# A change to a kernel

A Trainium2 kernel in Tile. Each change is traced through the code before it is run; then its result is given, and at the end why.

## The inputs

From the reference program:

~~~python
D_MODEL = 1024
BATCH = 1
SEQ = 1024
DEPTH = 2
A_HEAD_DIM = 64
A_Q_HEADS = 8
A_KV_HEADS = 2
WINDOW = 128
ROPE_THETA = 10000.0
B_HEADS = 4
B_HEAD_DIM = 128
B_CONV = 4
B_CHUNK = 64
LRU_WIDTH = D_MODEL
LRU_BLOCKS = 4
LRU_CONV = 4
LRU_C = 8.0
D_FF = 4 * D_MODEL
A_Q_W = A_Q_HEADS * A_HEAD_DIM
A_KV_W = A_KV_HEADS * A_HEAD_DIM
B_W = B_HEADS * B_HEAD_DIM
HYB_SPLITS = (A_Q_W, A_KV_W, A_KV_W, 3 * B_W, B_W, B_HEADS, B_HEADS)
HYB_PROJ = A_Q_W + 2 * A_KV_W + 4 * B_W + 2 * B_HEADS
MIX_W = A_Q_W + B_W
N_HYB = (DEPTH + 1) // 2
N_REC = DEPTH // 2
DN_ALPHA = (2 * DEPTH) ** 0.25
DN_BETA = (8 * DEPTH) ** -0.25
LN_EPS = 1e-5
NORM_EPS = 1e-6
kernel_name = 'hybrid_swa_deltanet_rglru_deepnorm_trunk'
~~~

The reference program's inputs, by name, type and shape:

~~~text
x: float32 [1, 1024, 1024]
hyb_w_in: float32 [1, 1024, 2824]
hyb_sinks: float32 [1, 8]
hyb_conv_w: float32 [1, 4, 1536]
hyb_a_log: float32 [1, 4]
hyb_dt_bias: float32 [1, 4]
hyb_norm_w: float32 [1, 128]
hyb_w_out: float32 [1, 1024, 1024]
rec_w_in: float32 [1, 1024, 2048]
rec_conv_w: float32 [1, 4, 1024]
rec_conv_b: float32 [1, 1024]
rec_w_a: float32 [1, 4, 256, 256]
rec_b_a: float32 [1, 1024]
rec_w_x: float32 [1, 4, 256, 256]
rec_b_x: float32 [1, 1024]
rec_lambda: float32 [1, 1024]
rec_w_out: float32 [1, 1024, 1024]
ln1_g: float32 [2, 1024]
ln1_b: float32 [2, 1024]
mlp_w1: float32 [2, 1024, 4096]
mlp_w2: float32 [2, 4096, 1024]
ln2_g: float32 [2, 1024]
ln2_b: float32 [2, 1024]
~~~

## The kernel

This version passes the check below. Parts that the changes do not touch are left out, as marked.

~~~python
import bisect
from contextlib import ExitStack
import numpy as np
import concourse.bass as bass
from concourse import mybir
from concourse._compat import with_exitstack
F32 = mybir.dt.float32
F32R = mybir.dt.float32r
I32 = mybir.dt.int32
AF = mybir.ActivationFunctionType
ALU = mybir.AluOpType
AX = mybir.AxisListType
PSUM = bass.MemoryType.PSUM
P = 128
D = 1024
T = 1024
CH = 512
NT = CH // P
KT = D // P
ALPHA = 4 ** 0.25
# ... lines 21 to 28 stand in the diff
RSQRT_MAGIC = 1597463007.0
GELU_C = 0.044715
GELU_S = 0.7978845608028654
LEVELS = (2, 4, 8, 16)
SM = dict(sinks=(0, 8), alog=(8, 4), dt=(12, 4), nw=(16, 1), hcw=(17, 48), rcw=(65, 32), rcb=(97, 8),
          rba=(105, 8), rbx=(113, 8), lam=(121, 8))
SM_W = 129
CM = dict(ident=(0, 128), U=(128, 128), M1=(256, 128), amask=(384, 256), blk=(640, 128), nm1=(768, 32), eye=(800, 32))
CM_LVL = 832
CM_W = CM_LVL + len(LEVELS) * 32
BLOCK, UNIT = "block", "unit"
NOSYNC = mybir.DependencyInfo(mybir.DependencyClass.NoSync, mybir.DependencyReason.SCHED_ONLY)
class Op:
    __slots__ = ("key", "t", "c", "end", "lag", "users")
    def __init__(self, key, t, c, lag=0.0):
        self.key, self.t, self.c, self.end, self.lag, self.users = key, t, c, t + c + lag, lag, []
class Clock:
    HOP = dict(V=0.3, S=0.3, G=0.3, P=0.40, D=0.0)
    NS = dict(V=(0.07, 1.04e-3), S=(0.095, 0.83e-3), G=(0.073, 2.25e-3))
    def __init__(self, tc, nc):
        self.tc, self.pe, self.now, self.last = tc, nc.tensor, 0.0, None
        self.queue = dict(V=[], S=[], G=[], D=[])
        self.read, self.written, self.old, self.slots, self.tag, self.first = {}, {}, {}, {}, {}, {}
        self.held = set()
    @staticmethod
    def span(a):
        st, n = a.ap[0]
# ... lines 56 to 60 left out
        return max((o.end for d in (self.read, self.written) for o in d.get(name, {}).values()), default=1e9)
# ... lines 62 to 64 left out
    def tile(self, tag, bufs, t):
        self.tag[t.name] = tag
        s = self.slots.setdefault(tag, [])
        if len(s) >= bufs:
            old = min(s, key=self.touch)
            self.reuse(t, old)
            s.remove(old)
        s.append(t.name)
        return t
    def bank(self, tag, bufs, n=1):
# ... lines 75 to 87 left out
        return max((o.end for o in self.hits((self.written,), aps)), default=0.0) + self.HOP["P"]
# ... lines 89 to 96 left out
        op.t, op.end = t, t + op.c + op.lag
# ... lines 98 to 112 left out
    def issue(self, key, outs, ins, c, t=0.0, lag=0.0, fresh=True):
        src = list(self.hits((self.written,), ins))
# ... lines 115 to 119 left out
        if key != "P":
# ... lines 121 to 124 left out
            for o in src + war:
                o.users.append(op)
        for a in outs:
            if a.name in self.tag:
                self.first[self.tag.pop(a.name)] = self.old[a.name] = op.t
        self.note(op, outs, ins)
        if key == "P":
            self.held.add(outs[0].name)
        else:
            self.held.difference_update(a.name for a in ins)
        return op
    def engine(self, eng, key):
        clk = self
        class Engine:
            def __getattr__(self, op):
                f = getattr(eng, op)
                def call(*a, **k):
                    aps = [x for x in (*a, *k.values()) if isinstance(x, bass.AP)]
                    outs = aps[:1] + ([k["accum_out"]] if "accum_out" in k else [])
                    if op == "tensor_tensor_reduce":
                        outs.append(aps.pop())
# ... lines 146 to 151 stand in the diff
                    c0, c1 = clk.NS[key]
                    if key == "S":
                        c0 += 0.093 * (len(ins) - 1)
                        if AF.Sqrt in a:
                            c0 += 1.3
                    if key == "V" and op == "tensor_copy" and ins[0].space != PSUM:
                        c1 *= 0.5
                    clk.issue(key, outs, ins, c0 + c1 * n)
                    return r
                return call
        return Engine()
    def _pe(self, ins, out, reads, cost, fresh=True):
        if self.last is not None:
            self.tc.add_manual_dep(ins.ins, self.last.ins.name, NOSYNC, reason="order")
# ... lines 166 to 175 stand in the diff
def trunk(ctx: ExitStack, tc, I, out):
# ... lines 177 to 183 stand in the diff
    wpool = ctx.enter_context(tc.tile_pool(name="wpool", bufs=2))
    tpool = ctx.enter_context(tc.tile_pool(name="tpool", bufs=1))
    pmm = ctx.enter_context(tc.tile_pool(name="pmm", bufs=4, space=PSUM))
    pmx = ctx.enter_context(tc.tile_pool(name="pmx", bufs=4, space=PSUM))
    dpool = ctx.enter_context(tc.tile_pool(name="dpool", bufs=1, space=bass.MemoryType.DRAM))
    uid = [0]
    def nm(s):
        uid[0] += 1
        return f"{s}_{uid[0]}"
    rings = dict(RINGS, g=GB)
    spare = {r: [] for r in (*RINGS, "g")}
    def take(r, t):
        rings[r] -= 1
        assert rings[r] >= 0, r
        clk.tag[t.name] = r
        if spare[r]:
            old = min(spare[r], key=clk.touch)
            spare[r].remove(old)
            clk.reuse(t, old)
        return t
# ... lines 204 to 210 stand in the diff
        rings[r] += len(tiles)
        spare[r] += [t.name for t in tiles]
        assert rings[r] <= (GB if r == "g" else RINGS[r])
    def need(r, n=1):
        return wait(lambda: rings[r] >= n)
    def after(t):
        return wait(lambda: clk.now >= t())
    def wait(cond):
        while not cond():
            yield BLOCK
    def mm_ps():
        return clk.tile("mm", 4, pmm.tile([P, 512], F32, tag="mm", name=nm("mm")))
    def mx_ps():
        return clk.tile("mx", 4, pmx.tile([P, 512], F32, tag="mx", name=nm("mx")))
    def v4(a):
        return a.rearrange("p (a b) -> p a b", a=4)
    def bc_last(a, n):
        return a.unsqueeze(2).to_broadcast([P, a.shape[1], n])
    def bc_mid(a, n):
        return a.unsqueeze(1).to_broadcast([P, n, a.shape[1]])
# ... lines 231 to 246 left out
    def softplus(o, x, n):
# ... lines 248 to 250 left out
        S.activation(e, ab, AF.Exp, scale=-1.0)
# ... lines 252 to 256 left out
        for k in (15, 13, 11, 9, 7, 5, 3):
            V.scalar_tensor_tensor(p, p, 1.0 / k, z2, ALU.add, ALU.mult)
        V.scalar_tensor_tensor(p, p, 1.0, z, ALU.add, ALU.mult)
        V.tensor_scalar(ab, x, 0.0, None, ALU.max)
        V.scalar_tensor_tensor(o, p, 2.0, ab, ALU.mult, ALU.add)
    def rsqrt(w, x, t, scale=1.0):
        V.tensor_scalar(w.bitcast(I32), x.bitcast(I32), -0.5, RSQRT_MAGIC, ALU.mult, ALU.add)
        c = 1.0
        for _ in range(3):
            if x.shape[1] == 1:
# ... lines 267 to 269 left out
                V.tensor_tensor(t, t, x, ALU.mult)
            V.scalar_tensor_tensor(w, t, 3.0 * c * c, w, ALU.subtract, ALU.mult)
            c = -2.0 * c * c * c
        V.tensor_scalar(w, w, scale / c, None, ALU.mult)
    nlam = kc[:, 44:52]
    V.tensor_scalar(nlam, W["lam"], -1.0, None, ALU.mult)
    softplus(rcs, nlam, 8)
# ... lines 277 to 305 stand in the diff
        def _g(self, hl, q):
            if (hl, q) not in self.g:
                self.g[hl, q] = gran(F32R)
            return self.g[hl, q].rearrange("p (k t) -> p k t", k=4)
        def claim(self):
            for q in range(2):
                for hl in "hl":
                    self._g(hl, q)
        def free(self, qs=(0, 1)):
            for q in qs:
                for hl in "hl":
                    free("g", self.g.pop((hl, q)))
# ... lines 318 to 324 left out
    def split_ps(h, l, ps):
        S.copy(h, ps)
        V.tensor_tensor(l, ps, h, ALU.subtract)
    def load_xT(c, x, k2):
        if c == 0:
            st = [ts("t") for _ in range(2)]
            for j in range(2):
# ... lines 332 to 346 stand in the diff
            mm3(ps, wh[b][:, c * P:(c + 1) * P], wl[b][:, c * P:(c + 1) * P], x.h(k), x.l(k), k == 0, k == KT - 1)
            if k < KT - 1:
                yield
        return ps
    def proj_tm(srcs, x, n, nk=KT, pre=None):
        ps = [mm_ps() for _ in range(NT)]
        for k2, src in enumerate(srcs):
            if pre is not None:
                pre(k2)
            wh, wl = wblock(src, 2 * n)
            for j in range(2):
                k = 2 * k2 + j
                for t in range(NT):
                    a, b = t * P, (t + 1) * P
                    mm3(ps[t][:, :n], x.h(k, a, b), x.l(k, a, b), wh[j], wl[j], k == 0, k == nk - 1)
# ... lines 362 to 364 left out
    def load_gb(which, r):
        g = [ts(r) for _ in range(4)]
# ... lines 367 to 370 left out
    def ytile(yg, n):
        return yg[n // 2][:, (n % 2) * 1024:(n % 2 + 1) * 1024]
    def ln_stats():
        return cpool.tile([P, NT, 12], F32, tag="lns", name=nm("lns"), bufs=2)
    def layernorm(yg, ls, which, r, yT, res, each=None):
# ... lines 376 to 386 left out
        def norm(n, i):
# ... lines 388 to 397 left out
            if each is not None:
                each(n, i, a)
        if yT is None:
            for n in range(NT):
                yield from wait(lambda: res.get("n", NT) > n)
# ... lines 403 to 406 left out
        else:
            coef(0, NT)
            norm(0, 0)
            for j, (n, i) in enumerate(halves):
                if j + 1 < len(halves):
                    norm(*halves[j + 1])
                yield at(ytile(yg, n)[:, i * 512:(i + 1) * 512])
                ps = mx_ps()
                for k in range(4):
                    f = (4 * i + k) * P
                    PE.transpose(ps[:, k * P:(k + 1) * P], ytile(yg, n)[:, f:f + P], ident)
# ... lines 418 to 489 stand in the diff
        for half in range(2):
            ps = yield from proj_tm([w[half * 4 + i] for i in range(4)], oT, 512)
            for n in range(NT):
                y = ytile(yg, n)[:, half * 512:(half + 1) * 512]
                V.scalar_tensor_tensor(y, y, ALPHA, ps[n], ALU.mult, ALU.add)
                V.bn_stats(ls[:, n, 6 * half:6 * half + 6], y)
            if half == 1:
                oT.free()
            yield UNIT
    angles = dict()
    att = dict(kT=None, v=None)
    def q_proj(c, x, st, oT):
        ps = yield from proj_tm([I["hin_q"][i] for i in range(4)], x, 512)
        st["q"] = [oT.quad(0, n) for n in range(NT)]
        for n in range(NT):
            split_ps(*st["q"][n], v4(ps[n]))
        yield UNIT
    def kv_proj(c, x, st, oT, pre):
        ps = yield from proj_tm([I["hin_kv"][i] for i in range(4)], x, 264, pre=pre)
        st["ba"] = cpool.tile([P, NT, 8], F32, tag="ba", name=nm("ba"), bufs=2)
        st["k"] = []
        st["v"] = []
        for n in range(NT):
            kr = cpool.tile([P, P], F32, tag="kraw", name=nm("kraw"), bufs=5)
# ... lines 514 to 543 left out
        ps = mx_ps()
# ... lines 545 to 547 left out
        ps = mx_ps()
# ... lines 549 to 555 left out
    def attn_block(c, n, st, oT, tl, o):
        vr = st["v"][n]
        yield from wait(lambda: "ok" in o)
# ... lines 559 to 599 left out
        for i, (_, vv) in enumerate(keys):
# ... lines 601 to 614 left out
    def delta_scalars(c, st):
        t = cpool.tile([P, 5, 4, NT], F32, tag="dsc", name=nm("dsc"), bufs=2)
        bl = st["ba"][:, :, 0:4].rearrange("p n h -> p h n")
        al = st["ba"][:, :, 4:8].rearrange("p n h -> p h n")
        beta, g, eG, et, el = (t[:, i] for i in range(5))
        S.activation(beta, bl, AF.Tanh, scale=0.5)
# ... lines 621 to 626 left out
        ps = mx_ps()
# ... lines 628 to 637 left out
    def conv4(raw, y, tmp, wt, bias=None):
# ... lines 639 to 646 left out
    def head_front(c, h, x, d, r):
        for j, name in enumerate("kqv"):
            yield from need(r, 1)
            yield from need("f", 2)
            raw, y, u = tl("f"), ts("f"), ts(r)
# ... lines 652 to 669 left out
        ps = yield from proj_fm(I["hin_fm"][h * 4 + 3], x)
        S.activation(z, ps, AF.Tanh, scale=0.5)
# ... lines 672 to 677 left out
    def head_mid(c, h, st, d, oT, r):
        yield from wait(lambda: "sc" in st)
# ... lines 680 to 683 left out
        sh, bb, sso, v2, rs = (sc[:, 24 + 4 * i:28 + 4 * i] for i in range(5))
# ... lines 685 to 704 left out
        ps = mx_ps()
        PE.matmul(ps, M1, E, start=True, stop=True)
        S.activation(E, ps, AF.Exp)
        yield from need(r, 2)
        QK, X = ts(r), ts(r)
# ... lines 710 to 724 left out
        ps = mx_ps()
# ... lines 726 to 753 left out
        ps = mx_ps()
# ... lines 755 to 763 left out
        ps = mx_ps()
# ... lines 765 to 773 left out
        ps = mx_ps()
# ... lines 775 to 778 left out
        ps = mx_ps()
# ... lines 780 to 783 left out
        ps = mx_ps()
# ... lines 785 to 791 left out
        for n in range(NT):
            a = slice(n * P, (n + 1) * P)
            first = c == 0 and n == 0
            R = sv[:, a]
# ... lines 796 to 824 left out
        V.tensor_scalar(v2, v2, 1.0 / (128.0 * 128.0), EPS, ALU.mult, ALU.add)
        rsqrt(rs, v2, tmp[:, 0:4], scale=0.5 * 128.0 ** -0.5)
        V.tensor_tensor(rs, rs, rq, ALU.mult)
        V.tensor_tensor(v4(O), v4(O), bc_last(rs, P), ALU.mult)
        yield from wait(lambda: "z" in d)
        yield at(O)
        ps = mx_ps()
        for n in range(NT):
            a = slice(n * P, (n + 1) * P)
            PE.transpose(ps[:, a], O[:, a], ident)
        z = TT
        G.tensor_tensor(z, oT.h(4 + h), oT.l(4 + h), ALU.add)
        V.scalar_tensor_tensor(z, ps, W["nw"], z, ALU.mult, ALU.mult)
        S.copy(oT.h(4 + h), z)
        V.tensor_tensor(oT.l(4 + h), z, oT.h(4 + h), ALU.subtract)
        free(r, E, XC)
        st["t"] = at(oT.l(4 + h))
        yield lambda: 0.0
# ... lines 843 to 856 stand in the diff
            else:
                G.tensor_copy(raw[:, 0:3], rhalo[:, i, :])
            S.copy(raw[:, 3:515], ps)
            if c == 0:
                G.tensor_copy(rhalo[:, i, :], raw[:, 512:515])
            wt = lambda k: W["rcw"][:, i * 4 + k:i * 4 + k + 1]
            conv4(raw, y, tmp, wt, W["rcb"][:, i:i + 1])
            S.copy(h, y)
            V.tensor_tensor(l, y, h, ALU.subtract)
            free("f", raw, tmp)
            xc.append(y)
            xch.append(h)
            xcl.append(l)
            t1 = at(l)
            yield UNIT
# ... lines 872 to 879 stand in the diff
            S.activation(g2, g2, AF.Tanh, scale=GELU_C * GELU_S)
            V.scalar_tensor_tensor(g2, g2, 1.0, ps, ALU.add, ALU.mult)
            gate.append(g2)
            yield UNIT
# ... lines 884 to 892 stand in the diff
        for j in range(2):
            i = 2 * b + j
            gp = []
            for g in range(2):
                ps = mx_ps()
                for k in range(2):
                    mm3(ps, whv[g][:, k, j * P:(j + 1) * P], wlv[g][:, k, j * P:(j + 1) * P], xch[k], xcl[k],
                        k == 0, k == 1)
# ... lines 901 to 908 stand in the diff
            S.activation(a, r, AF.Exp, bias=rcs[:, i:i + 1], scale=rcs[:, i:i + 1])
            last = S.activation(r, r, AF.Tanh, bias=rcn[:, i:i + 1], scale=rcn[:, i:i + 1])
            S.activation(w, a, AF.Square)
            V.scalar_tensor_tensor(r, w, 1.0, r, ALU.add, ALU.mult)
            V.scalar_tensor_tensor(iv, iv, 1.0, xc[j], ALU.add, ALU.mult)
        for j in range(2):
            r, a, iv, w = reg[j]
            sq = S.activation(w, r, AF.Sqrt, scale=0.25)
            if j == 0:
                tc.add_manual_dep(sq.ins, last.ins.name, NOSYNC, reason="one table switch")
        for j in range(2):
            i = 2 * b + j
            r, a, iv, w = reg[j]
            V.tensor_tensor(iv, iv, w, ALU.mult)
            hh = r
            init = 0.0 if c == 0 else rlast[:, i:i + 1]
            V.tensor_tensor_scan(hh, a, iv, init, ALU.mult, ALU.add)
            if c == 0:
                G.tensor_copy(rlast[:, i:i + 1], hh[:, 511:512])
            g2 = gate[j]
            V.scalar_tensor_tensor(g2, g2, 0.5, hh, ALU.mult, ALU.mult)
# ... lines 930 to 936 stand in the diff
    def spawn(g, t=0.0):
        mixers.append([lambda: t, g])
    def slots(n):
        slot["g"] = [gran() for _ in range(n // 4)]
        return [g[:, i * 512:(i + 1) * 512] for g in slot["g"] for i in range(4)]
    y2 = [dpool.tile([CH, D], F32, name=f"y2_{c}", tag=f"y2_{c}") for c in range(2)]
    st = [dict(), dict()]
    slot = dict(tl=None)
    def attn_preps(c, st, o):
        yield from wait(lambda: c == 0 or sts[0].get("att") == 4)
        angles["t"] = clk.tile("angles", 1, cpool.tile([P, 256], F32, tag="angles", name=nm("angles")))
        DA.dma_start(angles["t"], I["angles"][c])
        for n in range(NT):
            yield from wait(lambda: st.get("att", 0) >= n - 1)
            yield from attn_prep(c, n, st, slot["tl"], o[n])
    def attention(c, st, oT, o):
        for n in range(NT):
            yield from attn_block(c, n, st, oT, slot["tl"], o[n])
            st["att"] = n + 1
        if c == 1:
            free("g", *slot["g"])
    def load_x(c, x):
        yield from need("g", 4)
        x.claim()
        for k2 in range(KT // 2):
            load_xT(c, x, k2)
            t = clk.now + 7.0
            yield lambda: t
        st[c]["x"] = True
    def hybrid(c, x, oT, st, rs):
        d = [dict() for _ in range(4)]
        if c == 0:
# ... lines 969 to 974 stand in the diff
            yield from wait(lambda: sts[0].get("att", 0) >= 2)
            yield from kv_proj(c, x, st, oT, None)
        spawn(delta_scalars(c, st))
        def q():
            yield from need("g", 2)
            yield from q_proj(c, x, st, oT)
            o = [dict() for _ in range(NT)]
            spawn(attention(c, st, oT, o))
            spawn(attn_preps(c, st, o))
# ... lines 984 to 986 left out
        for h in range(4):
            if h or par:
                yield from head_front(c, h, x, d[h], rs[h % len(rs)])
            if not par and h:
                if h == 1:
                    yield from wait(lambda: "ln0" in sts[0])
                    yield from need("g", 2)
                yield from head_z(h - 1, x, oT, d[h - 1])
            yield from wait(lambda: h - st.get("scan", 0) < len(rs))
            spawn(head_mid(c, h, st, d[h], oT, rs[h % len(rs)]))
            if h == 1 and par:
                yield from q()
                yield from need("g", 2)
                yield from head_z(0, x, oT, d[0])
                yield from head_z(1, x, oT, d[1])
                spawn(load_x(1, xTs[1]))
        if par:
            yield from head_z(2, x, oT, d[2])
# ... lines 1005 to 1018 stand in the diff
        spawn(layernorm(s["yg"], ls, which, r, s["yT"], f))
        yield from wait(lambda: "done" in f)
    def mlp_ln(layer, c, s, r, last):
        ls = ln_stats()
        f = dict()
        s["x"] = None if last else ActT()
        def each(n, i, a):
            if last:
                DS.dma_start(out[c * CH + n * P:c * CH + (n + 1) * P, i * 512:(i + 1) * 512], a)
            elif i:
                DA.dma_start(y2[c][n * P:(n + 1) * P, :], ytile(s["yg"], n))
            if n % 2 and i:
                free("g", s["yg"][n // 2])
# ... lines 1032 to 1042 stand in the diff
    xTs = [ActT(), ActT()]
    def stream(c):
        s = dict(ln0=st[c])
# ... lines 1046 to 1071 stand in the diff
    streams = {c: stream(c) for c in range(2)}
    cur = shy = None
    idle = 0
    while streams or mixers:
        m = next((m for m in mixers if m[0]() + MARGIN <= clk.now), None) if clk.bank("mx", 4) <= clk.now else None
        if m is not None:
            r = next(m[1], "end")
            if r == "end":
                mixers.remove(m)
                idle = 0
            elif r is BLOCK:
                m[0] = lambda t=clk.now + 0.3 - MARGIN: t
# ... lines 1084 to 1089 left out
        for c in ([cur] if cur is not None else sorted(streams, key=lambda c: (c == shy, phase[c], c))):
            r = next(streams[c], "end")
# ... lines 1092 to 1106 left out
        clk.now = max(clk.now + 0.1, min([m[0]() + MARGIN for m in mixers], default=0.0))
# ... lines 1108 to 1110 left out
def _tm(w, width):
    k, n = w.shape
    return np.ascontiguousarray(
        w.reshape(k // 256, 2, P, n // width, width).transpose(3, 0, 2, 1, 4).reshape(-1, P, 2 * width))
def _layout(inputs):
    a = {k: np.asarray(v) for k, v in inputs.items()}
    r = {}
    x = a["x"][0]
    r["x"] = np.ascontiguousarray(x)
    r["xT"] = np.ascontiguousarray(x.T.reshape(KT, P, T).transpose(1, 0, 2))
    w = a["hyb_w_in"][0]
    qc = np.array([(kv * 4 + g) * 64 + d for g in range(4) for kv in range(2) for d in range(64)])
    r["hin_q"] = _tm(w[:, qc], 512)
    r["hin_kv"] = _tm(np.concatenate([w[:, 512:768], w[:, 2816:2824]], axis=1), 264)
    qkv = w[:, 768:2304]
    cols, taps = [], []
    for h in range(4):
        for off in (512, 0, 1024):
            cols.append(768 + off + h * P + np.arange(P))
            taps.append(off + h * P + np.arange(P))
        cols.append(2304 + h * P + np.arange(P))
    r["hin_fm"] = _fm(w[:, np.concatenate(cols)])
    wo = a["hyb_w_out"][0]
# ... lines 1134 to 1141 stand in the diff
        cols += [2 * b * P + np.arange(256), 1024 + 2 * b * P + np.arange(256)]
    r["rin"] = _fm(wi[:, np.concatenate(cols)])
    rg = np.stack([a["rec_w_a"][0], a["rec_w_x"][0]], axis=1).reshape(4, 2, 2, P, 256)
    r["rg"] = np.ascontiguousarray(rg.transpose(0, 3, 1, 2, 4).reshape(4, P, 1024))
    r["rout"] = _tm(a["rec_w_out"][0], 512)
    r["ln"] = np.ascontiguousarray(np.stack([a["ln1_g"][0], a["ln1_b"][0], a["ln2_g"][0], a["ln2_b"][0],
                                             a["ln1_g"][1], a["ln1_b"][1], a["ln2_g"][1], a["ln2_b"][1]]))
    sm = np.zeros((P, SM_W), np.float32)
# ... lines 1150 to 1152 left out
    put("sinks", np.broadcast_to(a["hyb_sinks"][0].reshape(2, 4).T.reshape(1, 8), (P, 8)))
    put("alog", np.broadcast_to(a["hyb_a_log"][0][None], (P, 4)))
    put("dt", np.broadcast_to(a["hyb_dt_bias"][0][None], (P, 4)))
    put("nw", a["hyb_norm_w"][0][:, None])
    put("hcw", a["hyb_conv_w"][0][:, np.concatenate(taps)].reshape(4, 12, P).transpose(2, 1, 0).reshape(P, 48))
    put("rcw", a["rec_conv_w"][0].reshape(4, 8, P).transpose(2, 1, 0).reshape(P, 32))
    for n, k in (("rcb", "rec_conv_b"), ("rba", "rec_b_a"), ("rbx", "rec_b_x"), ("lam", "rec_lambda")):
        put(n, a[k][0].reshape(8, P).T)
# ... lines 1161 to 1164 left out
def _consts():
# ... lines 1166 to 1174 left out
    put("amask", np.concatenate([np.where(k > q, 0.0, NEG), np.where(k <= q, 0.0, NEG)], axis=1))
    put("blk", q // 32 == k // 32)
    r, c32 = (i % 32)[:, None], np.arange(32)[None, :]
    put("eye", r == c32)
    put("nm1", np.where((r % 2 == 0) & (c32 == r + 1), -1.0, 0.0))
    for j, b in enumerate(LEVELS):
# ... lines 1181 to 1183 left out
def _angles():
    half = 32
    f = np.float32
    inv = f(10000.0) ** (-np.arange(half, dtype=f) / f(half))
    ang = np.arange(T, dtype=f)[:, None] * inv[None, :].astype(f)
    cs = np.stack([np.cos(ang).astype(f), np.sin(ang).astype(f)]).reshape(2, 2, NT, P, half)
    return np.ascontiguousarray(cs.transpose(1, 3, 0, 2, 4).reshape(2, P, 2 * NT * half))
def kernel(**inputs):
# ... lines 1192 to 1198 stand in the diff
    out = nc.dram_tensor("out", (T, D), F32, kind="ExternalOutput").ap()
    with _tile.TileContext(nc, schedule_with_timeline_sim=True) as tc:
        trunk(tc, aps, out)
    r = _run(nc, [arrays], core_ids=[0])
    return r.results[0]["out"].reshape(1, T, D)
~~~

## The check

Each version is built for the chip and then run in the instruction-level simulator with its race detector on. The run must end, and the outputs must be finite and agree with the reference within bounds. A version can fail by a data race, a semaphore race, a deadlock, NaN or inf, wrong values, a read of memory that it has not written, or a refusal by the build. The simulator fills memory that was never written with NaN and refuses most reads of bytes that still belong to an earlier tile. Tile gives a tile its slot at its first write; tiles of one tag take their slots in the order in which the code first writes them, while other ready work may be reordered; a deadlock over slots is found when the kernel is built.

## Change 1, to the kernel above

~~~diff
--- before.py
+++ after.py
@@ -21,8 +21,9 @@
 GB = 14
 HP = 50
 MARGIN = 0.5
-WB, HV, LG = 4, 5, 2
-RINGS = dict(t=11, s=9, f=4)
+WB, WS, HV, LG = 3, 3, 5, 2
+RINGS = dict(t=11, s=10, f=4)
+FW = 528
 LN_EPS = 1e-5
 EPS = 1e-6
 NEG = -1.0e30
@@ -146,6 +147,7 @@
                     ins = aps[1:]
                     r = f(*a, **k)
                     if op == "dma_start":
+                        ins = ins + outs if "accum_op" in k else ins
                         clk.issue("D", outs, ins, max(0.06, aps[0].nbytes() / 360e3), 0.0, 2.0)
                         return r
                     n = int(np.prod((ins or outs)[0].shape[1:]))
@@ -166,10 +168,11 @@
         self.last = ins
         self.now = self.issue("P", [out], reads, cost, self.now, 0.0, fresh).end
         return ins
-    def matmul(self, out, lhsT, rhs, start, stop):
+    def matmul(self, out, lhsT, rhs, start, stop, fresh=False):
         n = int(np.prod(rhs.shape[1:]))
         c = 0.00042 * n * (1 if rhs.dtype == F32R else 4) if lhsT.shape[-1] > 32 else 0.046
-        return self._pe(self.pe.matmul(out, lhsT, rhs, start=start, stop=stop), out, [lhsT, rhs], c, start)
+        ins = self.pe.matmul(out, lhsT, rhs, start=start, stop=stop, skip_group_check=fresh)
+        return self._pe(ins, out, [lhsT, rhs], c, start or fresh)
     def transpose(self, out, x, ident):
         return self._pe(self.pe.transpose(out, x, ident), out, [x], 0.00042 * 2 * out.shape[-1])
 @with_exitstack
@@ -177,7 +180,7 @@
     nc = tc.nc
     clk = Clock(tc, nc)
     V, G, S, PE = clk.engine(nc.vector, "V"), clk.engine(nc.gpsimd, "G"), clk.engine(nc.scalar, "S"), clk
-    DS, DA = clk.engine(nc.sync, "V"), clk.engine(nc.scalar, "V")
+    DS, DA, DG = clk.engine(nc.sync, "V"), clk.engine(nc.scalar, "V"), clk.engine(nc.gpsimd, "V")
     at = lambda *a: lambda: clk.ready(*a)
     cpool = ctx.enter_context(tc.tile_pool(name="cpool", bufs=1))
     gpool = ctx.enter_context(tc.tile_pool(name="gpool", bufs=GB))
@@ -204,7 +207,7 @@
     def gran(dt=F32):
         return take("g", gpool.tile([P, 2048], dt, tag="g", name=nm("g")))
     def tl(r, dt=F32):
-        return take(r, tpool.tile([P, 516], dt, tag=r, name=nm(r), bufs=RINGS[r]))
+        return take(r, tpool.tile([P, FW if r == "f" else 512], dt, tag=r, name=nm(r), bufs=RINGS[r]))
     def ts(r, dt=F32):
         return tl(r, dt)[:, :512]
     def free(r, *tiles):
@@ -277,29 +280,23 @@
     V.tensor_scalar(rcn, rcs, 4.0, None, ALU.mult)
     V.tensor_scalar(rcs, rcs, -4.0, None, ALU.mult)
     wcount = [0]
-    def wblock(src, n=1024, hl=None):
-        st = clk.tile("ws", 3, wpool.tile([P, 1024], F32, tag="ws", name=nm("ws"), bufs=3))[:, :n]
-        DS.dma_start(st, src)
+    def split(h, l, x, key):
+        wcount[0] += 1
+        (V.tensor_copy if wcount[0] % HV == 0 else S.copy)(h, x)
+        (G if key else V).tensor_tensor(l, x, h, ALU.subtract)
+    def wblock(src, n=1024, hl=None, pool=True):
+        st = clk.tile("ws", WS, wpool.tile([P, 1024], F32, tag="ws", name=nm("ws"), bufs=WS))[:, :n]
+        DS.dma_start(st if len(src.shape) == 2 else st.rearrange("p (q c) -> p q c", q=2), src)
+        if hl is None:
+            hl = [clk.tile(t, WB, wpool.tile([P, 1024], F32R, tag=t, name=nm(t), bufs=WB))[:, :n] for t in ("wh", "wl")]
+        h, l = hl
+        split(h, l, st, pool and wcount[0] % LG)
         m = n // 2
-        if hl is None:
-            hl = [clk.tile(t, WB, wpool.tile([P, 512], F32R, tag=t, name=nm(t), bufs=WB))[:, :m] for _ in range(2) for t in ("wh", "wl")]
-        for i in range(2):
-            h, l = hl[2 * i:2 * i + 2]
-            a = st[:, i * m:(i + 1) * m]
-            wcount[0] += 1
-            if wcount[0] % HV == 0:
-                V.tensor_copy(h, a)
-            else:
-                S.copy(h, a)
-            if wcount[0] % LG == 0:
-                G.tensor_tensor(l, a, h, ALU.subtract)
-            else:
-                V.tensor_tensor(l, a, h, ALU.subtract)
-        return ([hl[0], hl[2]], [hl[1], hl[3]])
-    def mm3(ps, lh, ll, rh, rl, start, stop):
-        PE.matmul(ps, lh, rh, start=start, stop=False)
-        PE.matmul(ps, lh, rl, start=False, stop=False)
-        PE.matmul(ps, ll, rh, start=False, stop=stop)
+        return [h[:, :m], h[:, m:]], [l[:, :m], l[:, m:]]
+    def mm3(ps, lh, ll, rh, rl, start, stop, more=False):
+        PE.matmul(ps, lh, rh, start=start, stop=False, fresh=more)
+        PE.matmul(ps, lh, rl, start=False, stop=False, fresh=more)
+        PE.matmul(ps, ll, rh, start=False, stop=stop, fresh=more)
     class ActT:
         def __init__(self):
             self.g = {}
@@ -332,15 +329,15 @@
                 DS.dma_start(st[j], I["xT"][:, 2 * k2 + j, :CH])
             free("t", *st)
         else:
-            st = clk.tile("ws", 3, wpool.tile([P, 1024], F32, tag="ws", name=nm("ws"), bufs=3))[:, :1024]
+            st = clk.tile("ws", WS, wpool.tile([P, 1024], F32, tag="ws", name=nm("ws"), bufs=WS))[:, :1024]
             DS.dma_start(st.rearrange("p (k t) -> p k t", k=2), I["xT"][:, 2 * k2:2 * k2 + 2, CH:])
             st = [st[:, :512], st[:, 512:]]
         for j in range(2):
             k = 2 * k2 + j
             S.copy(x.h(k), st[j])
             V.tensor_tensor(x.l(k), st[j], x.h(k), ALU.subtract)
-    def proj_fm(src, x, bank=None):
-        wh, wl = wblock(src)
+    def proj_fm(src, x, bank=None, pool=True):
+        wh, wl = wblock(src, pool=pool)
         ps = (bank or mm_ps)()
         for k in range(KT):
             b, c = divmod(k, 4)
@@ -418,72 +415,201 @@
                 h, l = yT.quad(i, n)
                 split_ps(h, l, v4(ps))
         res["done"] = True
-    def mlp(layer, yT, yg, ls, res=None):
-        w1, w2 = I[f"w1_{layer}"], I[f"w2_{layer}"]
-        for e in range(8):
-            sh, sl = [], []
-            yield from need("s", 9)
-            wb, own = [], []
-            if e == 7 and res is not None:
-                yield from need("g", 4)
-                for b in range(4):
-                    t = gran(F32R)
-                    own.append(t)
-                    wb.append(wblock(w2[e * 4 + b], hl=[t[:, i * 512:(i + 1) * 512] for i in range(4)]))
+    SUMS = dict(t1=("b11", "b12"), t3=("b12", "b22"), t2=("b11", "b12", "b22"), t4=("b11", "b12", "b22", "b21"))
+    QUARTER = dict(b11=0, b12=1, b22=2, b21=3)
+    tsum = [[{k: dpool.tile([2 * P, D], F32, name=f"{k}_{i}_{j}", tag=f"{k}_{i}_{j}") for k in SUMS} for j in range(4)]
+            for i in range(2)]
+    def w2_quarter(layer, j, q):
+        return tsum[layer][j][q] if q in SUMS else I[f"w2_{layer}"][j * 4 + QUARTER[q]]
+    summed = set()
+    def w2_sums():
+        rows = lambda x: x.rearrange("(a b) c -> a (b c)", b=2)
+        for layer, j in ((i, j) for i in range(2) for j in range(4)):
+            for k, (first, *_) in SUMS.items():
+                DS.dma_start(rows(tsum[layer][j][k]), rows(w2_quarter(layer, j, first)))
+            for i in range(1, 4):
+                t = clk.now + 8.0
+                yield lambda: t
+                for k, v in SUMS.items():
+                    if i < len(v):
+                        DG.dma_start(rows(tsum[layer][j][k]), rows(w2_quarter(layer, j, v[i])), accum_op=ALU.add)
+            summed.add((layer, j))
+            t = clk.now + 8.0
+            yield lambda: t
+    def mlp(layer, c, yT, yg, ls, res=None):
+        w1 = I[f"w1_{layer}"]
+        seen = set()
+        def accumulate(ps, n, half, sign, done):
+            y = ytile(yg, n)[:, half * 512:(half + 1) * 512]
+            op = ALU.add if sign > 0 else ALU.subtract
+            if (n, half) not in seen:
+                seen.add((n, half))
+                V.scalar_tensor_tensor(y, y, ALPHA, ps, ALU.mult, op)
+            else:
+                V.tensor_tensor(y, y, ps, op)
+            if done:
+                V.bn_stats(ls[:, n, 6 * half:6 * half + 6], y)
+        either = lambda n: next((r for r in "st" if rings[r] >= n), None)
+        left = [32]
+        def used():
+            left[0] -= 1
+            if left[0] == 0:
+                yT.free()
+                st[c]["m7"] = layer
+        def straight(e, done):
+            j, i = divmod(e, 2)
+            yield from wait(lambda: either(8))
+            ring = either(8)
+            own = [(ts(ring, F32R), ts(ring, F32R)) for _ in range(4)]
             for f in range(4):
+                h, l = own[f]
                 ps = yield from proj_fm(w1[e * 4 + f], yT)
-                h, l, r = ts("s", F32R), ts("s", F32R), ts("s")
+                used()
+                r = clk.tile("r", 2, wpool.tile([P, 512], F32, tag="r", name=nm("r"), bufs=2))
                 S.activation(r, ps, AF.Relu)
                 S.activation(h, r, AF.Square)
                 G.tensor_tensor(r, r, r, ALU.mult)
                 V.tensor_tensor(l, r, h, ALU.subtract)
-                free("s", r)
-                sh.append(h)
-                sl.append(l)
-                if e == 7 and f == 3:
-                    yT.free()
                 yield UNIT
-            if e == 7 and res is not None:
-                for n in range(NT):
-                    a, b = n * P, (n + 1) * P
-                    for half in range(2):
-                        ps = mm_ps()
-                        for f in range(4):
-                            wh, wl = wb[half * 2 + f // 2]
-                            mm3(ps, sh[f][:, a:b], sl[f][:, a:b], wh[f % 2], wl[f % 2], f == 0, f == 3)
-                            yield
-                        y = ytile(yg, n)[:, half * 512:(half + 1) * 512]
-                        V.tensor_tensor(y, y, ps, ALU.add)
-                        V.bn_stats(ls[:, n, 6 * half:6 * half + 6], y)
-                    res["n"] = n + 1
-                    if n == 0:
-                        res["start"]()
-                    yield UNIT
-                free("g", *own)
-                free("s", *sh, *sl)
-                return
             for half in range(2):
                 ps = [mm_ps() for _ in range(NT)]
                 for p in range(2):
-                    wh, wl = wblock(w2[(e * 2 + half) * 2 + p])
-                    for j in range(2):
-                        f = 2 * p + j
+                    wh, wl = wblock(w2_quarter(layer, j, f"b{i + 1}{half + 1}")[p * P:(p + 1) * P])
+                    for k in range(2):
+                        h, l = own[2 * p + k]
                         for n in range(NT):
                             a, b = n * P, (n + 1) * P
-                            mm3(ps[n], sh[f][:, a:b], sl[f][:, a:b], wh[j], wl[j], f == 0, f == 3)
-                            if f == 3:
-                                y = ytile(yg, n)[:, half * 512:(half + 1) * 512]
-                                if e == 0:
-                                    V.scalar_tensor_tensor(y, y, ALPHA, ps[n], ALU.mult, ALU.add)
-                                else:
-                                    V.tensor_tensor(y, y, ps[n], ALU.add)
-                                if e == 7:
-                                    V.bn_stats(ls[:, n, 6 * half:6 * half + 6], y)
-                            if f < 3 or n < NT - 1:
+                            mm3(ps[n], h[:, a:b], l[:, a:b], wh[k], wl[k], p + k == 0, p + k == 2)
+                            if p + k == 2:
+                                accumulate(ps[n], n, half, 1, done)
+                            if p + k < 2 or n < NT - 1:
                                 yield
                 if half == 1:
-                    free("s", *sh, *sl)
+                    free(ring, *(z for hl in own for z in hl))
                 yield UNIT
+        def hidden(f, z):
+            ps = yield from proj_fm(w1[f], yT, mx_ps, False)
+            used()
+            S.activation(z, ps, AF.Relu)
+            S.activation(z, z, AF.Square)
+            yield UNIT
+        def seven(j, g, done):
+            yield from wait(lambda: (layer, j) in summed)
+            A = {f"a{r + 1}{q + 1}": v4(g[q])[:, :, r * 256:(r + 1) * 256] for q in range(2) for r in range(2)}
+            bank = {}
+            for i, (a, b, acc, out, sign, last) in enumerate((
+                    ("a12", "b21", "R", (0, 0), 1, False), ("a11", "b11", "X", (0, 0), 1, True),
+                    ("a21", "t1", "R", (1, 1), 1, False), ("a21", "t2", "X", (0, 1), -1, False),
+                    ("a12", "b22", "R", (0, 1), 1, True), ("a21", "t3", "X", (1, 1), -1, True),
+                    ("a22", "t4", "X", (1, 0), 1, True))):
+                if i == 2:
+                    V.tensor_tensor(A["a21"], A["a21"], A["a22"], ALU.subtract)
+                elif i == 3:
+                    V.tensor_tensor(A["a21"], A["a21"], A["a11"], ALU.subtract)
+                elif i == 4:
+                    V.tensor_tensor(A["a12"], A["a12"], A["a21"], ALU.add)
+                elif i == 5:
+                    V.scalar_tensor_tensor(A["a21"], A["a21"], -1.0, A["a22"], ALU.mult, ALU.subtract)
+                start = i < 3
+                if start:
+                    bank[acc] = [mm_ps() for _ in range(2)]
+                for p in range(2):
+                    yield from wait(lambda: either(2))
+                    ring = either(2)
+                    ah, al = ts(ring, F32R), ts(ring, F32R)
+                    ah2, al2 = (z.rearrange("p (k t) -> p k t", k=2) for z in (ah, al))
+                    x = A[a][:, 2 * p:2 * p + 2]
+                    S.copy(ah2, x)
+                    V.tensor_tensor(al2, x, ah2, ALU.subtract)
+                    wh, wl = wblock(w2_quarter(layer, j, b)[p * P:(p + 1) * P], pool=False)
+                    for k in range(2):
+                        for t in range(2):
+                            mm3(bank[acc][t], ah2[:, k, t * P:(t + 1) * P], al2[:, k, t * P:(t + 1) * P], wh[k], wl[k],
+                                start and p + k == 0, p + k == 2, not start)
+                            if p + k == 2:
+                                accumulate(bank[acc][t], 2 * out[0] + t, out[1], sign, done and last)
+                            if k + t < 2:
+                                yield
+                    free(ring, ah, al)
+                    if i == 6 and p == 1:
+                        free("g", *g)
+                    yield UNIT
+        def ends():
+            yield from need("g", 5)
+            raw = gran()
+            blocks = [gran(F32R) for _ in range(4)]
+            wb = [wblock(w2_quarter(layer, 3, f"b2{i // 2 + 1}")[i % 2 * P:(i % 2 + 1) * P],
+                         hl=(t[:, 0:1024], t[:, 1024:2048])) for i, t in enumerate(blocks)]
+            for f in range(4):
+                yield from hidden(28 + f, raw[:, f * 512:(f + 1) * 512])
+            res["end"] = (raw, blocks, wb)
+        def finish():
+            raw, blocks, wb = res["end"]
+            hid = []
+            for f in range(4):
+                yield from need("s", 2)
+                h, l = ts("s", F32R), ts("s", F32R)
+                x = raw[:, f * 512:(f + 1) * 512]
+                S.copy(h, x)
+                V.tensor_tensor(l, x, h, ALU.subtract)
+                hid.append((h, l))
+            free("g", raw)
+            for n in range(NT):
+                a, b = n * P, (n + 1) * P
+                for half in range(2):
+                    ps = mm_ps()
+                    for f in range(4):
+                        wh, wl = wb[half * 2 + f // 2]
+                        h, l = hid[f]
+                        mm3(ps, h[:, a:b], l[:, a:b], wh[f % 2], wl[f % 2], f == 0, f == 3)
+                        yield
+                    accumulate(ps, n, half, 1, True)
+                res["n"] = n + 1
+                if n == 0:
+                    res["start"]()
+                yield UNIT
+            free("s", *(z for hl in hid for z in hl))
+            free("g", *blocks)
+        def first(j):
+            yield from need("g", 2)
+            g = [gran() for _ in range(2)]
+            for f in range(8):
+                yield from hidden(j * 8 + f, v4(g[f // 4])[:, f % 4, :])
+            hids[j] = g
+        def weave(a, b, every):
+            left = [(a, 1), (b, every)] if a is not None else [(b, every)]
+            while left:
+                stuck = True
+                for gen, k in list(left):
+                    for _ in range(k):
+                        r = next(gen, "end")
+                        if r is BLOCK:
+                            break
+                        stuck = False
+                        while r is not UNIT and r != "end":
+                            yield r
+                            r = next(gen, "end")
+                        if r == "end":
+                            left.remove((gen, k))
+                            break
+                        yield UNIT
+                if stuck:
+                    yield BLOCK
+        hids = {}
+        e = 0
+        if res is not None:
+            yield from straight(6, False)
+        while e < 8 and not ((c == 1 or sts[1].get("op", -1) >= layer) and rings["g"] >= 2 and e % 2 == 0):
+            yield from straight(e, e == 7)
+            e += 1
+        if e < 8:
+            n = 3 if res is not None else 4
+            yield from first(e // 2)
+            for j in range(e // 2, n):
+                nxt = first(j + 1) if j + 1 < n else ends() if res is not None else None
+                yield from weave(nxt, seven(j, hids.pop(j), j == 3), 2)
+        if res is not None:
+            yield from finish()
     def out_proj(w, oT, resid, yg, ls):
         for n in range(NT):
             DA.dma_start(ytile(yg, n), resid(n))
@@ -843,14 +969,14 @@
         st["mids"] = st.get("mids", 0) + 1
     rhalo = cpool.tile([P, 8, 3], F32, name="rhalo")
     rlast = cpool.tile([P, 8], F32, name="rlast")
-    def rec_block(c, b, x, hT, s):
+    def rec_block(c, b, x, hT, s, ring):
         xc, xch, xcl = [], [], []
         for j in range(2):
             i = 2 * b + j
-            yield from need("t", 3)
+            yield from need(ring, 3)
             yield from need("f", 2)
             raw, tmp = tl("f"), ts("f")
-            y, h, l = ts("t"), ts("t", F32R), ts("t", F32R)
+            y, h, l = ts(ring), ts(ring, F32R), ts(ring, F32R)
             ps = yield from proj_fm(I["rin"][4 * b + j], x)
             if c == 0:
                 G.memset(raw[:, 0:3], 0.0)
@@ -872,8 +998,8 @@
         gate = []
         for j in range(2):
             i = 2 * b + j
-            yield from need("t", 1)
-            g2 = ts("t")
+            yield from need(ring, 1)
+            g2 = ts(ring)
             ps = yield from proj_fm(I["rin"][4 * b + 2 + j], x, mx_ps)
             S.activation(g2, ps, AF.Square)
             V.scalar_tensor_tensor(g2, g2, 1.0 / GELU_C, ps, ALU.add, ALU.mult)
@@ -884,9 +1010,9 @@
         if b == 3:
             x.free()
         yield from after(t1)
-        yield from need("t", 2)
+        yield from need(ring, 2)
         yield from need("f", 2)
-        tt = [ts("t"), ts("t"), ts("f"), ts("f")]
+        tt = [ts(ring), ts(ring), ts("f"), ts("f")]
         wh, wl = wblock(I["rg"][b])
         whv, wlv = ([z.rearrange("p (k c) -> p k c", k=2) for z in w] for w in (wh, wl))
         reg = [tt, None]
@@ -901,8 +1027,8 @@
                     yield
                 gp.append(ps)
             if j == 1:
-                free("t", *xch, *xcl)
-                reg[1] = [ts("t") for _ in range(4)]
+                free(ring, *xch, *xcl)
+                reg[1] = [ts(ring) for _ in range(4)]
             r, a, iv, w = reg[j]
             S.activation(r, gp[0], AF.Tanh, bias=hba[:, i:i + 1], scale=0.5)
             S.activation(iv, gp[1], AF.Tanh, bias=hbx[:, i:i + 1], scale=0.5)
@@ -930,7 +1056,7 @@
             S.copy(hT.h(i), g2)
             V.tensor_tensor(hT.l(i), g2, hT.h(i), ALU.subtract)
         free("f", *tt[2:])
-        free("t", *tt[:2], *reg[1], *xc, *gate)
+        free(ring, *tt[:2], *reg[1], *xc, *gate)
         s["t"] = at(hT.l(2 * b + 1))
         yield UNIT
     mixers = []
@@ -969,6 +1095,7 @@
             slot["tl"] = slots(8)
             yield from kv_proj(c, x, st, oT, lambda k2: load_xT(c, x, k2))
             DS.dma_start(csb, I["consts"])
+            spawn(w2_sums(), 60.0)
         else:
             yield from wait(lambda: "x" in st)
             yield from head_front(c, 0, x, d[0], rs[0])
@@ -1005,14 +1132,16 @@
         yield from head_z(3, x, oT, d[3])
         x.free()
         yield from wait(lambda: st.get("mids") == 4 and st.get("att") == 4)
-    def mix_out(w, oT, resid, which, r, s, t):
+    def mix_out(w, oT, resid, which, r, s, t, hold):
         yield from after(t)
         yield from need("g", 2)
         s["yg"] = [gran() for _ in range(2)]
         ls = ln_stats()
         yield from out_proj(w, oT, resid, s["yg"], ls)
+        s["ln0"]["op"] = which // 2
         s["yT"] = ActT()
         f = dict()
+        yield from wait(hold)
         yield from need("g", 4)
         s["yT"].claim()
         s["ln0"]["ln0"] = True
@@ -1032,11 +1161,14 @@
         if last and c == 1:
             f["n"] = 0
             f["start"] = lambda: spawn(layernorm(s["yg"], ls, 2 * layer + 1, r, None, f, each))
-            yield from mlp(layer, s["yT"], s["yg"], ls, f)
+            yield from mlp(layer, c, s["yT"], s["yg"], ls, f)
         else:
-            yield from mlp(layer, s["yT"], s["yg"], ls)
+            yield from mlp(layer, c, s["yT"], s["yg"], ls)
             if not last:
+                if c == 0:
+                    yield from wait(lambda: "m7" in sts[1])
                 yield from need("g", 4)
+                s["x"].claim()
             spawn(layernorm(s["yg"], ls, 2 * layer + 1, r, s["x"], f, each))
         yield from wait(lambda: "done" in f)
     sts = st
@@ -1046,26 +1178,21 @@
         xT, oT = xTs[c], ActT()
         yield from hybrid(c, xT, oT, st[c], ("t", "s") if c == 0 else ("t",))
         yield from mix_out(I["hout"], oT, lambda n: I["x"][c * CH + n * P:c * CH + (n + 1) * P, :], 0,
-                           "s" if c == 0 else "t", s, st[c]["t"])
-        st[c]["ln1"] = True
-        if c == 1:
-            st[0]["go"] = True
+                           "s" if c == 0 else "t", s, st[c]["t"], lambda: c == 0 or "m7" in sts[0])
         phase[c] = 1
         yield from mlp_ln(0, c, s, "t", False)
         phase[c] = 0
-        if c == 0:
-            yield from wait(lambda: "ln1" in st[1])
-        else:
-            yield from wait(lambda: "rec" in st[0])
         hT = ActT()
         light[c] = True
         for b in range(4):
+            yield from wait(lambda: c == 0 or sts[0].get("rb", 0) > b)
             if b % 2 == 0:
                 yield from need("g", 2)
-            yield from rec_block(c, b, s["x"], hT, s)
+            yield from rec_block(c, b, s["x"], hT, s, "ts"[c])
+            st[c]["rb"] = b + 1
         light[c] = False
-        yield from mix_out(I["rout"], hT, lambda n: y2[c][n * P:(n + 1) * P, :], 2, "t", s, s["t"])
-        st[c]["rec"] = True
+        yield from mix_out(I["rout"], hT, lambda n: y2[c][n * P:(n + 1) * P, :], 2, "t", s, s["t"],
+                           lambda: c == 0 or sts[0].get("m7") == 1)
         phase[c] = 2
         yield from mlp_ln(1, c, s, "t", True)
     phase, light = [0, 0], [False, False]
@@ -1134,8 +1261,8 @@
     r["hout"] = _tm(wo[np.concatenate([qc, 512 + np.arange(512)])], 512)
     for l in range(2):
         r[f"w1_{l}"] = _fm(a["mlp_w1"][l])
-        w2 = a["mlp_w2"][l].reshape(8, 2, 2, P, 2, 512)
-        r[f"w2_{l}"] = np.ascontiguousarray(w2.transpose(0, 4, 1, 3, 2, 5).reshape(32, P, 1024))
+        w2 = a["mlp_w2"][l].reshape(4, 2, 2, 2, P, 2, 512).transpose(0, 1, 5, 2, 4, 3, 6).reshape(4, 4, 2 * P, 1024)
+        r[f"w2_{l}"] = np.ascontiguousarray(w2[:, [0, 1, 3, 2]].reshape(16, 2 * P, 1024))
     wi = a["rec_w_in"][0]
     cols = []
     for b in range(4):
@@ -1192,7 +1319,7 @@
     import concourse.bacc as _bacc
     import concourse.tile as _tile
     from concourse.bass_utils import run_bass_kernel_spmd as _run
-    nc = _bacc.Bacc("TRN2", target_bir_lowering=False, num_devices=1)
+    nc = _bacc.Bacc("TRN2", target_bir_lowering=False, num_devices=1, dynamic_dma_scratch_size=1024)
     arrays = _layout(inputs)
     aps = {k: nc.dram_tensor(k, v.shape, mybir.dt.from_np(v.dtype), kind="ExternalInput").ap()
            for k, v in arrays.items()}
~~~

### Trace

1. Hunks in order.
 - Constants: `WB, WS, HV, LG = 3, 3, 5, 2`, ring `s` 10, `FW = 528`.
 - Clock: `accum_op` outputs become inputs; `matmul` gains `fresh`, which sets `skip_group_check`.
 - `DG` issues DMAs from gpsimd; `tl` is 512 wide except ring `f`.
 - `wblock` and `split`: `wh`/`wl` become [128,1024]; `mm3` gains `more`.
 - `load_xT` uses `WS`; `proj_fm` gains `pool`.
 - `mlp` is rewritten: DRAM tiles `tsum`, `w2_sums`, `straight`, `hidden`, `seven`, `ends`, `finish`, `weave`; PSUM tags `mm`, `mx`.
 - `rec_block` takes a ring name.
 - `hybrid` spawns `w2_sums`; `mix_out` takes `hold` and sets the flag `op`; `mlp_ln` and `stream` get flags `m7`, `rb`.
 - `_layout` reorders `w2`; the builder gets `dynamic_dma_scratch_size=1024`.

2. SBUF. `wh`/`wl` go from 2·4·2048 = 16384 to 2·3·4096 = 24576 bytes per partition. `r` adds 4096. Rings go from 24·2064 = 49536 to 21·2048 + 4·2112 = 51456. Growth is 8192 + 4096 + 1920 = 14208. The Trainium skill's SBUF page puts the DMA-descriptor scratch at 16 KiB; shrinking it to 1 KiB would release 15360. The growth is covered, apart from unprinted padding.

3. Ring widths. `raw[:, 3:515]` needs 515 words and `raw` comes from ring `f`, now 528 wide. Ring `s` in `rec_block` for c = 1: 3+3 for y, h, l, then 2 gates, then 2 in `tt` make 10. The four freed by `free(ring, *xch, *xcl)` are retaken as four. The peak is exactly 10, which the ring holds.

4. Weight layout. `reshape(4,2,2,2,P,2,512).transpose(0,1,5,2,4,3,6)` gives j, row half, column half, p, partition, k, column. The four quarters appear as b11, b12, b21, b22; `[0, 1, 3, 2]` reorders them to b11, b12, b22, b21, matching `QUARTER`. Rows `p * P:(p + 1) * P` hold 1024 columns as k·512, matching `wh[k]` with hidden tile 2p+k. In `straight`, e = 6 gives j = 3, i = 0 and w1 blocks 24..27. `ends` reads 28..31 and b21/b22. Those agree.

5. Do seven products give the four quarters? Trip 0 and 1: c11 = a12·b21 + a11·b11. Trip 2: `a21` becomes a21−a22 and a new R = (a21−a22)(b11+b12). Trip 3: `a21` becomes a21−a22−a11 and X = a11b11 + (a21−a22−a11)(b11+b12+b22), subtracted from c12. Trip 4 adds (a12+a21−a22−a11)b22 to R. R−X leaves a11b12 + a12b22.

6. Trip 5: the `scalar_tensor_tensor` yields −(a21−a22−a11)−a22 = a11−a21. X gains (a11−a21)(b12+b22). c22 is trip 2's R minus this X, which reduces to a21b12 + a22b22. Trip 6 adds a22·t4; a11 cancels, leaving a21b11 + a22b21. The algebra closes. `done and last` is true once per quarter (trips 1, 4, 5, 6), after all additions, so `bn_stats` sees final data.

7. Accumulation bits. X has `start` only in trip 1 at p+k = 0. Later trips use `start=False` on a bank whose bits remain set, so they add, as the Trainium skill's PSUM page states for a matmul without `first_mm`. The same page allows a synchronised read in the middle of a group, and VectorE reading between trips is ordered by Tile. The value stays correct.

8. Who writes `tsum` before `wblock` reads it? `seven` waits on `(layer, j) in summed`, set after all DMAs are emitted, so the dependency tracker sees writer before reader. First copy, then accumulates i = 1, 2, 3 go to the same DRAM tile. The Trainium skill's DMA page requires an accumulate to wait for the earlier DMA's semaphore and to be issued from GpSimd; `DG` is gpsimd and Tile orders the read-modify-write on the tile. The 8 µs yields are pacing only.

9. Counter `left`. c = 0 or layer 0: `first` four times gives 32 calls, or mixed with `straight` at 4 each. Last layer c = 1: straight(6) 4, first(0..2) 24, ends 4 = 32. `yT.free()` follows the last `proj_fm` emission. `first` covers e//2 on, entered only at even e. Granules in `ends`: yg 2, yT 4, current `g` 2, so 6 of 14 remain for the 5 needed once stream 0 has released its own.

10. PSUM `mm` slots. In `seven`, from trip 2 to trip 4 X holds two banks and R two: all four. `hidden` uses `mx_ps`, so weaving costs no `mm` slot. Yet `yield UNIT` occurs with banks live. Can the other stream write an `mm` tile there? PE order is chained by `add_manual_dep`, so such a tile could wait on X, whose later matmuls stand behind it.

11. For c = 0, `seven` starts only if stream 1 has `op >= layer`; stream 1 then stands at `wait(hold)` until `m7`. `m7` comes with the last hidden tile, before seven(3). Stream 1 must then run a whole layernorm and goes into `first`, on `mx`, in layer 0; in layer 1 it meets straight(6) on `mm`, though sorting at equal phase prefers c = 0.

12. For c = 1 in layer 0, `m7` lets stream 0 claim `x`, run a layernorm and reach `rec_block`, whose first `proj_fm` uses `mm`. Trips 0..4 of seven(3) take about 10 units of 12 matmuls, near 26 µs. The layernorm needs DMA loads, an rsqrt chain and eight dependent halves on a VectorE nearly filled by the splits, a comparable time. Which comes first depends on the stream loop, left out at 1092 to 1106. A collision is possible, not shown.

13. `weave` passes BLOCK only if every generator left in it is stuck; in it the waits of `seven` take 2 ring tiles atomically, so no partial hold forms there. `hold` and `m7` form no cycle: stream 0 waits on stream 1's `m7`, whose own hold was met earlier.

14. Weighing: algebra, layout, space and DRAM ordering close. The riskiest access is an `mm` write by the other stream while `seven` keeps X and R; the holds on `m7` and the layernorm behind them separate the two in time. The forecast is a pass, with a slot deadlock at build as the main alternative.

Verdict before the run: it passes the check (chance of passing: 62 in 100).

### Result

The version deadlocked.

~~~text
DeadlockException: Deadlock detected!
Tile mm_1738_11430 (needed by I-11431, InstMatmult from kernel.py::174) is waiting for a slot of tag 'mm' of pool 'pmm' (bufs=4); all of that tag's slots are held by mm_1679_11176, mm_1680_11177, mm_1701_11299, mm_1702_11300.
Tile wh_1756_11540 (needed by I-11542, InstTensorCopy from kernel.py::148) is waiting for a slot of tag 'wh' of pool 'wpool' (bufs=3); all of that tag's slots are held by wh_1736_11426, wh_1742_11472, wh_1750_11495.
Tile ws_1769_11618 (needed by I-11619, InstDMACopy from kernel.py::148) is waiting for a slot of tag 'ws' of pool 'wpool' (bufs=3); all of that tag's slots are held by ws_1755_11538, ws_1759_11559, ws_1765_11599.
Tile s_1807_11818 (needed by I-11820, InstTensorCopy from kernel.py::148) is waiting for a slot of tag 's' of pool 'tpool' (bufs=10); all of that tag's slots are held by s_1739_11466, s_1740_11467, s_1753_11534, s_1754_11535, s_1763_11595, s_1764_11596, s_1773_11653, s_1774_11654, s_1793_11750, s_1794_11751.
If the tiles on a line above must be live at the same time, raise bufs= for their tag or give some of them another tag.
  line 1327, in kernel: with _tile.TileContext(nc, schedule_with_timeline_sim=True) as tc:
~~~

## Trying a fix

Step 10 found it. `mm_1738_11430` asks for a fifth bank while `mm_1679`, `mm_1680`, `mm_1701` and `mm_1702` hold all 4, likely `seven`'s X and R. The PE order puts their closing matmuls behind I-11431; the `wh`, `ws` and `s` lines follow.

~~~diff
--- before.py
+++ after.py
@@ -338,4 +338,6 @@
             V.tensor_tensor(x.l(k), st[j], x.h(k), ALU.subtract)
     def proj_fm(src, x, bank=None, pool=True):
+        if bank is None:
+            yield from wait(lambda: not sevens)
         wh, wl = wblock(src, pool=pool)
         ps = (bank or mm_ps)()
@@ -347,4 +349,5 @@
         return ps
     def proj_tm(srcs, x, n, nk=KT, pre=None):
+        yield from wait(lambda: not sevens)
         ps = [mm_ps() for _ in range(NT)]
         for k2, src in enumerate(srcs):
@@ -423,4 +426,5 @@
         return tsum[layer][j][q] if q in SUMS else I[f"w2_{layer}"][j * 4 + QUARTER[q]]
     summed = set()
+    sevens = set()
     def w2_sums():
         rows = lambda x: x.rearrange("(a b) c -> a (b c)", b=2)
@@ -473,4 +477,5 @@
                 yield UNIT
             for half in range(2):
+                yield from wait(lambda: not sevens)
                 ps = [mm_ps() for _ in range(NT)]
                 for p in range(2):
@@ -495,5 +500,6 @@
             yield UNIT
         def seven(j, g, done):
-            yield from wait(lambda: (layer, j) in summed)
+            yield from wait(lambda: (layer, j) in summed and not sevens)
+            sevens.add(c)
             A = {f"a{r + 1}{q + 1}": v4(g[q])[:, :, r * 256:(r + 1) * 256] for q in range(2) for r in range(2)}
             bank = {}
@@ -533,4 +539,5 @@
                     free(ring, ah, al)
                     if i == 6 and p == 1:
+                        sevens.remove(c)
                         free("g", *g)
                     yield UNIT
@@ -556,4 +563,5 @@
             free("g", raw)
             for n in range(NT):
+                yield from wait(lambda: not sevens)
                 a, b = n * P, (n + 1) * P
                 for half in range(2):
~~~

While one `seven` keeps banks across its units, every other `mm` user and the other `seven` wait, so no fifth tile enters the PE order. The owner needs only two ring tiles per step, and its woven `hidden` uses `mx`, so the lock should always be released. The risks are the left-out stream loop meeting BLOCK at these places, a granule shortage from the new order, and a later fault so far hidden. Chance of passing: 72 in 100.

The patched version passed the check.

The run passes: the patch cures the fault for the check; it was not run on a chip. It adds more order than needed: one `sevens` flag covers all seven products, though two `mm` banks are free outside the third to fifth, so single-bank `proj_fm` calls lose that overlap. "The owner needs only two ring tiles per step" is false: `ws`, `wh` and `wl` slots too, and banks at `start`. No run tested the `finish` wait alone. Each wait is tested only before its sum begins, so it also relies on no `seven` starting at the plain `yield`s inside that sum. That rests on the stream loop, whose lines 1092 to 1106 are left out. That "every other `mm` user" waits is seen only for the printed callers.

## Why change 1 failed

The deciding rule, from the code and the message: a slot frees only after its tile's last access, read or write, and the PE order is fixed by `add_manual_dep`. An open sum must therefore leave free every bank that a call placed before its closing matmuls will take.

Before the change, `mlp` closed and read each four-bank group before `yield UNIT`, so no sum stayed open across a `yield UNIT`. At the plain `yield`s inside a group a mixer could place matmuls, and the printed mixers take `mx` banks. That the other stream does not run at those yields rests on left-out lines of the loop.

On a chip. The build stops while the instructions are being ordered, so no program exists and nothing reaches a chip.

The trace in hindsight. Steps 10 to 12 reached the mechanism: "such a tile could wait on X, whose later matmuls stand behind it". Step 12 even named a possible collision, with the stream 0 `rec_block`; the message does not say which generator asked for `mm_1738_11430`. The error is in what followed: it set "near 26 µs" against "a comparable time" for the layernorm, and step 14 turned this into "the holds on `m7` and the layernorm behind them separate the two in time". No printed line of change 1 enforces that.

`m7` is set with the last `hidden`, before the fourth `seven` begins, so it can release stream 0 into the interval where four banks fill. `clk.tile` records a reuse when `len(s) >= bufs` and never blocks, and the only bank test printed in the loop is `clk.bank("mx", 4)`. The patched version supplies a test that does block, `wait(lambda: not sevens)`.

Recounted, the bank counts of step 10 and the 26 µs of step 12 stand.

To carry over. When a change keeps accumulation banks open across a yield to another generator, and instruction order on the engine is chained, count the free slots of that tag for every generator that can run meanwhile. Where the count falls short, look for a line that blocks that generator; an estimate of timing is not one.
